# A change to a kernel

A Trainium2 kernel in Tile. Each change is traced through the code before it is run; then its result is given, and at the end why.

## The inputs

From the reference program:

~~~python
D_MODEL = 1024
BATCH = 1
SEQ = 512
DEPTH = 1
CHUNK = 64
N_MEM = 256
EPS = 1e-6
NEG_INF = -1e30
N_NORMS = 6
BRANCH_DIM = D_MODEL // 2
N_BRANCH = 3
HEAD_DIM = 64
A_Q_HEADS = BRANCH_DIM // HEAD_DIM
A_KV_HEADS = 2
A_GROUP = A_Q_HEADS // A_KV_HEADS
A_Q_DIM = A_Q_HEADS * HEAD_DIM
A_KV_DIM = A_KV_HEADS * HEAD_DIM
WINDOW = 128
WINDOW_CHUNKS = WINDOW // CHUNK
ATT_BLOCK = 128
SGU_CHUNK = 128
SGU_GROUPS = 4
SGU_DIM = BRANCH_DIM
SGU_GROUP_DIM = SGU_DIM // SGU_GROUPS
POOL_WINDOWS = (2, 4, 8, 16)
POOL_GROUPS = 4
POOL_DIM = BRANCH_DIM
POOL_GROUP_DIM = POOL_DIM // POOL_GROUPS
IN_SIZES = (A_Q_DIM, A_KV_DIM, A_KV_DIM, SGU_DIM, SGU_DIM, POOL_DIM, N_BRANCH * D_MODEL)
IN_DIM = A_Q_DIM + 2 * A_KV_DIM + 2 * SGU_DIM + POOL_DIM + N_BRANCH * D_MODEL
MEM_HEADS = 4
MEM_HEAD_DIM = 128
MEM_DIM = MEM_HEADS * MEM_HEAD_DIM
D_FF = 4 * D_MODEL
kernel_name = "hybrid_gated_parallel_streaming_trunk"
_drawn_inputs = setup_inputs
def setup_inputs(seed: int = 0) -> dict:
    key = jax.random.key(seed)
    ks = jax.random.split(key, 20)
    f32 = jnp.float32
    def dense(k, shape, fan_in):
        return jax.random.normal(k, shape, f32) * (fan_in ** -0.5)
    return {
        "x": jax.random.normal(ks[0], (BATCH, SEQ, D_MODEL), f32),
        "mem": jax.random.normal(ks[1], (BATCH, N_MEM, D_MODEL), f32),
        "g_norm": 1.0 + 0.1 * jax.random.normal(ks[2], (DEPTH, N_NORMS, D_MODEL), f32),
        "g_mem": 1.0 + 0.1 * jax.random.normal(ks[3], (DEPTH, D_MODEL), f32),
        "w_in": dense(ks[4], (DEPTH, D_MODEL, IN_DIM), D_MODEL),
        "attn_sinks": 0.5 * jax.random.normal(ks[5], (DEPTH, A_Q_HEADS), f32),
        "w_spatial": dense(ks[6], (DEPTH, SGU_GROUPS, SGU_CHUNK, SGU_CHUNK), SGU_CHUNK),
        "b_spatial": 1.0 + 0.1 * jax.random.normal(ks[7], (DEPTH, SGU_GROUPS, SGU_CHUNK), f32),
        "g_sgu": 1.0 + 0.1 * jax.random.normal(ks[8], (DEPTH, SGU_DIM), f32),
        "w_pool": dense(ks[9], (DEPTH, POOL_GROUPS, POOL_GROUP_DIM, POOL_GROUP_DIM), POOL_GROUP_DIM),
        "pool_scale": 1.0 + 0.1 * jax.random.normal(ks[10], (DEPTH, POOL_DIM), f32),
        "w_branch": dense(ks[11], (DEPTH, N_BRANCH, BRANCH_DIM, D_MODEL), BRANCH_DIM),
        "w_out": dense(ks[12], (DEPTH, D_MODEL, D_MODEL), D_MODEL),
        "w_q_mem": dense(ks[13], (DEPTH, D_MODEL, MEM_DIM), D_MODEL),
        "w_kv_mem": dense(ks[14], (DEPTH, D_MODEL, 2 * MEM_DIM), D_MODEL),
        "w_o_mem": dense(ks[15], (DEPTH, MEM_DIM, D_MODEL), MEM_DIM),
        "w_up": dense(ks[16], (DEPTH, D_MODEL, D_FF), D_MODEL),
        "w_down": dense(ks[17], (DEPTH, D_FF, D_MODEL), D_FF),
    }
def setup_inputs(seed=0):
    import zlib
    import numpy as np
    out = dict(_drawn_inputs(seed))
    spreads = {}
    factors = {'attn_sinks': 23.983}
    for name, (base, spread) in spreads.items():
        noise = np.random.default_rng([zlib.crc32(name.encode()), seed]).standard_normal(out[name].shape)
        drawn = base * np.exp(spread * noise) if base else spread * noise
        out[name] = __import__('jax').numpy.asarray(drawn.astype(out[name].dtype))
    for name, factor in factors.items():
        out[name] = (out[name] * factor).astype(out[name].dtype)
    return out
~~~

## The kernel

This version passes the check below. Parts that the changes do not touch are left out, as marked.

~~~python
import math
from contextlib import ExitStack
import numpy as np
import concourse.bass as bass
import concourse.tile as tile
from concourse import mybir
from concourse._compat import with_exitstack
F32 = mybir.dt.float32
F32R = mybir.dt.float32r
AF = mybir.ActivationFunctionType
ALU = mybir.AluOpType
AX = mybir.AxisListType
P = 128
D = 1024
S = 512
NT = S // P
KD = D // P
HALF = 256
M = 256
EPS = 1e-6
NEG = -8e30
NSLOT, NHALF, NBIG = 27, 9, 8
NRING = 6
WARM = 10
NKVQ = 6
LAG = 2
FILL0 = 2
AHEAD = 4
UPK, UP0 = 4, 5
NPAIR = (2, 4, 4, 4)
FIRST = (0, 4, 12, 20, 28)
T_SV = 0
T_SU = T_SV + 4
T_PC = T_SU + 4
T_GATE = T_PC + 4
T_BR = T_GATE + 24
T_OUT = T_BR + 12
T_QM = T_OUT + 8
T_KM = T_QM + 4
T_VM = T_KM + 4
T_OM = T_VM + 4
T_UP = T_OM + 4
T_DN = T_UP + 32
N_W = T_DN + 32
C_ID, C_MA, C_M0, C_RC = 0, 128, 384, 640
C_N = 672
V_G, V_GM, V_PS = 0, 48, 56
V_N = 60
@with_exitstack
def trunk(ctx: ExitStack, tc: tile.TileContext, wkvq, xT, xt0, memT, wst, cst, vec, rows, wsp, wpl, out):
    nc = tc.nc
    tn = ctx.enter_context(tc.tile_pool(name="tn", bufs=1))
    per = ctx.enter_context(tc.tile_pool(name="per", bufs=1))
    wp = ctx.enter_context(tc.tile_pool(name="wp", bufs=1))
    sl = ctx.enter_context(tc.tile_pool(name="sl", bufs=1))
    p1 = ctx.enter_context(tc.tile_pool(name="p1", bufs=1, space=bass.MemoryType.PSUM))
    cp = ctx.enter_context(ExitStack())
    pp = cp.enter_context(tc.tile_pool(name="pp", bufs=7, space=bass.MemoryType.PSUM))
    cs = per.tile([P, C_N], F32, name="cs")
    vc = per.tile([P, 64], F32, name="vc")[:, :V_N]
    ident = cs[:, C_ID:C_ID + P]
    ones = tn.tile([P, 1], F32, name="ones")
    tn.tile([P, 112], F32, name="fill")
    mhalf = tn.tile([P, 4], F32, name="mhalf")
    def slot(name, dt=F32, shape=None):
        return sl.tile(shape or [P, S], dt, name=name, tag="slot", bufs=NSLOT)
    late, extra = [], []
    def half(name):
        return late[1].tile([P, HALF], F32, name=name, tag="half", bufs=NHALF)
    def tiny(name, bufs=3):
        return tn.tile([P, 4], F32, name=name, tag=name, bufs=bufs)
    def pair(name, shape=None):
        return slot(name + "h", F32R, shape), slot(name + "l", F32R, shape)
    def pair_of(pool, name):
        return tuple(pool.tile([P, S], F32R, name=name + z, tag="act", bufs=2 * KD) for z in "hl")
    nbank = [0]
    def bank(name="ps"):
        nbank[0] += 1
        return (pp if nbank[0] % 8 else p1).tile([P, 512], F32, name=name, tag="ps" if nbank[0] % 8 else "t0")
    keep = tc.keep_in_program_order
    def mm(*args, **kw):
        keep(nc.tensor.matmul(*args, **kw))
    def turn(o, i):
        keep(nc.tensor.transpose(o, i, ident))
    wdma = {}
    nparts = [0]
    def parts_of(name, shape=None, at=0):
        nparts[0] += 1
        more = nparts[0] % (NRING + len(extra))
        pool, n = (extra[more], 1) if more < len(extra) else (wp, NRING)
        got = [pool.tile([P, 1024 + P], F32R, name=f"w{c}{name}", tag=f"w{c}", bufs=n) for c in ("hi", "lo")]
        if at is None:
            return got
        got = [z[:, at:at + 1024] for z in got]
        return tuple(z.rearrange("p (a b) -> p a b", a=shape[1]) if shape else z for z in got)
    nraw = [0]
    def wraw(i):
        nraw[0] += 1
        pool = late[0] if len(extra) > 1 and nraw[0] % 2 else wp
        return pool.tile([P, 1024], F32, name=f"wraw{i}", tag="wraw", bufs=2)
    def wtile(i, fence=(), at=0):
        raw, (hi, lo) = wraw(i), parts_of(i, None, at)
        wdma[i] = nc.sync.dma_start(raw, wst[i]).ins
        with ExitStack() as c:
            for ins in fence:
                c.enter_context(tc.issue_after(ins))
            split(hi, lo, raw)
        return hi, lo
    def after(i, dst, src):
        with tc.issue_after(wdma[i]):
            nc.sync.dma_start(dst, src)
    def free(ins):
        return ins
    def split(hi, lo, src, order=free):
        return (order(nc.scalar.copy(hi, src)).ins,
                order(nc.vector.tensor_tensor(lo, src, hi.bitcast(F32), op=ALU.subtract)).ins)
    def split_scaled(hi, lo, src, g, order=free):
        order(nc.scalar.activation(hi, src, AF.Identity, scale=g))
        order(nc.vector.scalar_tensor_tensor(lo, src, g, hi.bitcast(F32), op0=ALU.mult, op1=ALU.subtract))
    def mm3(o, a, b, first, last):
        mm(o, lhsT=a[0], rhs=b[0], start=first, stop=False)
        mm(o, lhsT=a[0], rhs=b[1], start=False, stop=False)
        mm(o, lhsT=a[1], rhs=b[0], start=False, stop=last)
    def blk(w, j, n=P):
        return tuple(z[:, j * n:(j + 1) * n] for z in w)
    def cut(act, lo, hi):
        return tuple(z[:, lo:hi] for z in act)
    def halfcut(hf):
        return hf * HALF, (hf + 1) * HALF
    def gemm(w, act, j0, nk, ps, lo=0, hi=S):
        for k in range(nk):
            mm3(ps, blk(w, j0 + k), cut(act[k], lo, hi), k == 0, k == nk - 1)
    def sqacc(sacc, src, first, n, eng=None, order=free):
        if first:
            order(nc.scalar.activation(sacc, src, AF.Square))
        else:
            sq = half("sq") if n == HALF else slot("sq")
            order(nc.scalar.activation(sq, src, AF.Square))
            order((eng or nc.vector).tensor_tensor(sacc, sacc, sq, op=ALU.add))
    class Rstd:
        def __init__(self, sacc, n, dim=D):
            self.t = n // P
            ps = bank()
            for i in range(self.t):
                mm(ps[:, i:i + 1], lhsT=sacc[:, i * P:(i + 1) * P], rhs=ones, start=True, stop=True)
            ms, self.rs = tiny("ms"), tiny("rs", 4)
            nc.vector.tensor_scalar(ms[:, :self.t], ps[:, :self.t], 1.0 / dim, EPS, op0=ALU.mult, op1=ALU.add)
            nc.gpsimd.tensor_tensor(self.rs[:, :self.t], ms[:, :self.t], mhalf[:, :self.t], op=ALU.pow)
        def spread(self):
            ps = bank()
            for i in range(self.t):
                mm(ps[:, i * P:(i + 1) * P], lhsT=self.rs[:, i:i + 1].broadcast_to([P, P]), rhs=ident,
                   start=True, stop=True)
            return ps[:, :self.t * P]
        def copied(self):
            n = self.t * P
            t = half("rb") if n == HALF else slot("rb")
            self.end = nc.vector.tensor_copy(t, self.spread()).ins
            return t
    with ExitStack() as c1:
        a = c1.enter_context(tc.tile_pool(name="a", bufs=1))
        def whole(name, dt=F32, shape=None):
            return a.tile(shape or [P, 4, HALF], dt, name=name, tag="s", bufs=8)
        rows2 = [a.tile([P, 2, S], F32, name=f"xr{i}", tag="wq", bufs=4) for i in range(4)]
        prob = {0: whole("s0")}
        warm, ps = slot("warm"), bank()
# ... lines 167 to 173 left out
        sink = tn.tile([P, 8], F32, name="sink")
        raw = [(a.tile([P, 4 * S], F32, name=f"rawk{k}", tag="y", bufs=4) if 1 < k < 6 else wraw(f"k{k}"), *parts_of(f"k{k}"))
# ... lines 176 to 186 left out
        for k in range(KD):
            split_scaled(*xg[k], x0[k], vc[:, V_G + k:V_G + k + 1], keep)
            for lo, hi in pieces if not k else [(0, NKVQ * P)]:
                r, h, l = (z[:, lo:hi] for z in raw[k])
                split(h, l, r, keep)
            if k:
                sqacc(sacc, x0[k - 1], k == 1, S, order=keep)
        sqacc(sacc, x0[KD - 1], False, S, order=keep)
        def block(i, w=None, fence=()):
            ps = bank()
            gemm(w or wtile(i, fence), xg, 0, KD, ps)
            return ps
        def scaled(ps, name):
            t = slot(name)
            nc.vector.tensor_tensor(t, ps, rb0, op=ALU.mult)
            return t
# ... lines 203 to 211 left out
        def slot1(name, dt=F32, shape=None):
            return a.tile(shape or [P, S], dt, name=name, tag="slot1", bufs=4)
        kk = slot1("kh", F32R), slot1("kl", F32R)
        split(*kk, scaled(pk, "ks"))
        vh, vl = (slot1(z, F32R, [P, NT, P]) for z in ("vh", "vl"))
        q = []
        for b in range(4):
            q.append(pair(f"q{b}"))
            qend = split(*q[b], scaled(pq[b], f"qs{b}"))
        vs = scaled(pv, "vs")
        def quad(name, dt=F32R):
            return a.tile([P, 4, S], dt, name=name, tag="y", bufs=4)
        yah, yal = quad("yah"), quad("yal")
        nsink = tn.tile([P, 8], F32, name="nsink")
# ... lines 226 to 230 left out
        def products(n):
            ks = max(n - 1, 0) * P
            ps = {(h, bp): bank() for bp in range(2) for h in range(2)}
            for b in range(4):
                for x, y, z in ((0, 0, 0), (0, 1, 1), (1, 0, 2)):
                    for h in range(2):
                        r = slice(h * 64, (h + 1) * 64)
                        mm(ps[h, b // 2][:, b % 2 * 256:(b % 2 + 1) * 256], lhsT=q[b][x][r, n * P:(n + 1) * P],
                           rhs=kk[y][r, ks:ks + 256], start=z == 0, stop=z == 2)
            for h in range(2):
                raws[2 * n + h] = [ps[h, bp] for bp in range(2)]
# ... lines 242 to 260 left out
        def normalised(i):
            es, den, rd = stats[i]
            with tc.high_priority():
                nc.vector.tensor_tensor(den, den, es, op=ALU.add)
                nc.vector.reciprocal(rd, den)
                if i >= len(units) - 2:
                    nc.vector.tensor_tensor(prob[i], prob[i], rd.unsqueeze(2).broadcast_to([P, 4, HALF]), op=ALU.mult)
                    return
            for b in range(4):
                z = prob[i][:, b, :]
                nc.scalar.activation(z, z, AF.Identity, scale=rd[:, b:b + 1])
        def turned(i):
            n, h = units[i]
            ptr[i] = tuple(whole(f"t{i}{z}", F32R, [P, 2, S]) for z in "hl")
            for kb in range(2 if n else 1):
                pt = bank()
                for b in range(4):
                    turn(pt[:, b * P:(b + 1) * P], prob[i][:, b, kb * P:(kb + 1) * P])
                with tc.high_priority():
                    ends[i] = split(*(z[:, kb, :] for z in ptr[i]), pt)
        def mixed(i):
            n, h = units[i]
            r = slice(h * 64, (h + 1) * 64)
            ks = max(n - 1, 0)
            po = bank()
            nb = 2 if n else 1
            for kb in range(nb):
                mm3(po, (vh[:, ks + kb, :], vl[:, ks + kb, :]), tuple(z[:, kb, :] for z in ptr[i]), kb == 0, kb == nb - 1)
            po4 = po[r].rearrange("p (b i) -> p b i", b=4)
            split(yah[r, :, n * P:(n + 1) * P], yal[r, :, n * P:(n + 1) * P], po4)
        def fence(j):
            i = j - FILL0 - AHEAD
            if i >= 0:
                return exps[min(i, len(exps) - 1)], maxed[min(i, len(exps) - 1)]
            return qend if j > 1 else ()
        ssv = tn.tile([P, NT], F32, name="ssv")
        vn, wsv = [], []
        def vgate(t):
            if not wsv:
                wsv.extend(wtile(T_SV + i, fence(8 + i)) for i in range(4))
            ps = bank()
            for k in range(KD):
                mm3(ps, cut(xg[k], t * P, (t + 1) * P), blk(wsv[k // 2], k % 2, 512), k == 0, k == KD - 1)
            vn.append(ps)
        def vgelu(t):
            gv = slot1(f"gv{t}")
            nc.scalar.activation(gv, vn[t], AF.Gelu_apprx_tanh, scale=r0.rs[:, t:t + 1])
            nc.scalar.activation(slot("sq"), gv, AF.Square, accum_out=ssv[:, t:t + 1])
            vn[t] = gv
        c, u = quad("c", F32), quad("u", F32)
        def into(z, g, i, j):
            nc.vector.tensor_tensor(z[:, g, :], block(i, None, fence(j)), rb0, op=ALU.mult)
# ... lines 313 to 327 left out
        for i in range(len(units) + LAG):
            if i == 0:
                for _ in range(FILL0):
                    fill.pop(0)()
            if i < len(units):
                if i % 2 == 0:
# ... lines 334 to 337 left out
            if i >= LAG:
                turned(i - LAG)
            fill.pop(0)()
            if i == 0:
                pt = bank()
                for n in range(NT):
                    turn(pt[:, n * P:(n + 1) * P], vs[:, n * P:(n + 1) * P])
                split(vh, vl, pt.rearrange("p (n c) -> p n c", n=NT))
            if i >= LAG:
                mixed(i - LAG)
# ... lines 348 to 367 left out
        def sub(o, p, q):
            nc.vector.tensor_tensor(o, p, q, op=ALU.subtract)
        def add(o, p, q):
            nc.vector.tensor_tensor(o, p, q, op=ALU.add)
        def mul(o, p, q):
            nc.vector.tensor_tensor(o, p, q, op=ALU.mult)
        def each(y):
            return [tuple(z[:, b, :] for z in y) for b in range(4)]
        ys = {0: each((yah, yal))}
        ncr = tn.tile([P, NT], F32, name="nrs")
        nc.vector.tensor_scalar_mul(ncr, r0.rs, -1.0)
        xs = {i: tuple(whole(f"x{i}{z}", F32R) for z in "hl") for i in (5, 7, 6, 3)}
        def quarters(j):
            lo, hi = rows2[j], rows2[2 + j]
            with tc.issue_after(exps[-1]):
                for i in range(2):
                    for r, k in ((lo, 2 * j + i), (hi, 4 + 2 * j + i)):
                        nc.scalar.activation(r[:, i, :], r[:, i, :], AF.Identity, scale=vc[:, V_G + k:V_G + k + 1])
            a0, a1, b0, b1 = lo[:, :, :HALF], lo[:, :, HALF:], hi[:, :, :HALF], hi[:, :, HALF:]
            def cast(i, src, sign=None):
                h, l = (z[:, 2 * j:2 * j + 2, :] for z in xs[i])
                if sign:
                    split_scaled(h, l, src, sign)
                else:
                    split(h, l, src)
            sub(b1, b1, a1)
            cast(5, b1)
            sub(a1, a0, a1)
            cast(7, a1)
            add(a0, a0, b1)
            cast(6, a0, -1.0)
            sub(b0, a0, b0)
            cast(3, b0)
        def block_of(i, j, tb):
            t = slice(tb * P, (tb + 1) * P)
            if i in xs:
                return tuple(z[:, j, t] for z in xs[i])
            hf, k = {1: (0, j), 2: (0, 4 + j), 4: (1, 4 + j)}[i]
            return tuple(z[:, hf * HALF + tb * P:hf * HALF + (tb + 1) * P] for z in xg[k])
        wq, sg, acc, pss = {}, {}, {}, {}
        def quarter(n, ab, of="wq"):
            got = []
            for pp in range(2):
                t = (a.tile([P, 1024], F32, name=f"wq{ab}", tag="wq", bufs=4) if of == "wq" else wraw(f"q{ab}"))
                nc.sync.dma_start(t, wst[T_GATE + 8 * n + 2 * ab + pp])
                got.append(t)
            return got
        def gathered(n):
            wq[0], wq[1] = quarter(n, 0), quarter(n, 1)
        def plus(q, n, ab):
            for pp in range(2):
                nc.gpsimd.dma_start(q[pp], wst[T_GATE + 8 * n + 2 * ab + pp], accum_op=ALU.add)
        def gready(n, i):
# ... lines 421 to 439 left out
            for pp in range(2):
                w = parts_of(f"g{i}")
                split(*w, src[pp])
                ws.append(w)
            if i == 5:
# ... lines 445 to 449 left out
        GROUP = {1: "y", 6: "y", 7: "y", 4: "y", 5: "z", 3: "z", 2: "x"}
        AT = {1: (0, 0), 2: (0, 0), 6: (0, 1), 3: (0, 1), 7: (1, 1), 4: (1, 0)}
# ... lines 452 to 481 left out
        def bunit(n, cc, t, ws):
            ps = bank()
            for b in range(4):
                mm3(ps, cut(ys[n][b], t * P, (t + 1) * P), cut(ws[b // 2], b % 2 * 512, b % 2 * 512 + 512), b == 0, b == 3)
            if n == 0:
                acc[t, cc] = slot(f"acc{t}{cc}")
                nc.scalar.copy(acc[t, cc], ps)
            else:
                z = sg[t, cc]
                mul(z, z, ps)
                add(acc[t, cc], acc[t, cc], z)
        def bready(n, cc):
            return [wtile(T_BR + 4 * n + 2 * cc + p) for p in range(2)]
        def spatial():
            yb = quad("ybh"), quad("ybl")
            ys[1] = each(yb)
            for g in range(4):
                ps = bank()
                for n in range(NT):
                    mm(ps[:, n * P:(n + 1) * P], lhsT=vn[n][:, g * P:(g + 1) * P], rhs=wsT[:, g, :], start=True, stop=True)
                t = slot(f"sp{g}")
                nc.vector.tensor_tensor(t.rearrange("p (n i) -> p n i", n=NT), ps.rearrange("p (n i) -> p n i", n=NT),
                                        bsp[:, g:g + 1, :].broadcast_to([P, NT, P]), op=ALU.add)
                mul(t, t, u[:, g, :])
                split(*ys[1][g], t)
        def pooled():
            ps = [bank() for _ in range(4)]
            for g in range(4):
                mm(ps[g], lhsT=wpool[:, g, :], rhs=c[:, g, :], start=True, stop=True)
            yc = quad("ych"), quad("ycl")
            ys[2] = each(yc)
            for g in range(4):
                split_scaled(*ys[2][g], ps[g], vc[:, V_PS + g:V_PS + g + 1])
# ... lines 515 to 531 left out
        G = [1, 5, 2, 6, 7, 4, 3]
        steps = [("B", 0, 0), ("B", 0, 1), ("S",), ("P",)] + [("G", 0, i) for i in G] + [("G", 1, i) for i in G] + [
            ("B", 1, 0), ("B", 1, 1)] + [("G", 2, i) for i in G] + [("E", 0), ("E", 1)]
        got = {}
        def prepare(st):
            if st == ("B", 0, 1):
                quarters(0)
                for t in range(NT):
                    nc.vector.scalar_tensor_tensor(vn[t], vn[t], rsv[:, t:t + 1], gsg, op0=ALU.mult, op1=ALU.mult)
            if st == ("S",):
                quarters(1)
                gathered(0)
            if st[0] == "B":
                return bready(*st[1:])
            if st[0] == "G":
                return gready(*st[1:])
            if st[0] == "E":
                return bready(2, st[1])
        for n in range(-2, len(steps)):
            if n + 2 < len(steps):
                got[n + 2] = prepare(steps[n + 2])
            if n < 0:
                continue
            st = steps[n]
            if st[0] == "B":
                for t in range(NT):
# ... lines 558 to 562 left out
            if st[0] == "G":
                gproduct(*st[1:], got[n])
        e = got[len(steps) - 2], got[len(steps) - 1]
        for t, cc in ((0, 0), (0, 1), (1, 0), (1, 1), (2, 0), (3, 0), (2, 1), (3, 1)):
            bunit(2, cc, t, e[cc])
            if (t, cc) == (2, 0):
                merged(0)
    late.append(ctx.enter_context(tc.tile_pool(name="late", bufs=1)))
    x, xend = {}, {}
    def gvec(i, k):
        return vc[:, V_G + i * KD + k:V_G + i * KD + k + 1]
    def rstd(ss, name):
        ms, rs = tiny("ms")[:, 0:1], tiny(name, NT)[:, 0:1]
        nc.vector.scalar_tensor_tensor(ms, ss[:, 0:1], EPS, ss[:, 1:2], op0=ALU.add, op1=ALU.add)
        nc.gpsimd.tensor_tensor(rs, ms, mhalf[:, 0:1], op=ALU.pow)
        return rs
    def squares(ss, c, src):
        nc.scalar.activation(slot("sq"), src, AF.Square, scale=1.0 / 32, accum_out=ss[:, c:c + 1])
    def residual(t, ss, yg):
        rs = rstd(ss, "ry")
        for c in range(2):
            xend[t] = nc.vector.scalar_tensor_tensor(x[t][c], yg[c], rs, x[t][c], op0=ALU.mult, op1=ALU.add).ins
    def factor(t):
        ss = tiny("sx")
        for c in range(2):
            squares(ss, c, x[t][c])
        return rstd(ss, "rx")
# ... lines 590 to 603 left out
    with ExitStack() as c2:
        m = c2.enter_context(tc.tile_pool(name="m", bufs=1))
        late.append(m)
        def big(name, dt=F32, shape=None):
            return m.tile(shape or [P, 4, HALF], dt, name=name, tag="big", bufs=NBIG)
# ... lines 609 to 612 left out
        def fetched(k):
            mt[k] = half(f"mt{k}")
            nc.gpsimd.dma_start(mt[k], memT[k * P:(k + 1) * P, :])
        def memory(k):
            if k + 4 < KD:
                fetched(k + 4)
            split_scaled(*mx[k], mt[k], vc[:, V_GM + k:V_GM + k + 1])
            sqacc(ssm, mt[k], k == 0, M, nc.gpsimd)
        for k in range(4):
            fetched(k)
        def grow(name, at):
            g = big(name, F32, [P, 1024])
            nc.gpsimd.dma_start(g, rows[0:1, at:at + 1024].broadcast_to([P, 1024]))
            return g
# ... lines 627 to 629 left out
        def projected(c, t):
            ps = bank()
            for k in range(KD):
                mm3(ps, cut(mg[k], t * P, (t + 1) * P), blk(wout[c, k // 2], k % 2, 512), k == 0, k == KD - 1)
            if c == 0:
                sss[t] = tiny("sy", NT)
            squares(sss[t], c, ps)
            ygs[t, c] = slot("yg") if c else yg0[t // 2][:, t % 2, :]
            mul(ygs[t, c], ps, g1[:, c * 512:(c + 1) * 512])
            if c:
                residual(t, sss[t], (ygs[t, 0], ygs[t, 1]))
        xm = [pair_of(m, f"xm{k}") for k in range(KD)]
        for c in range(2):
            for p in range(4):
                wout[c, p] = wtile(T_OUT + 4 * c + p)
            if not c:
                extra.append(late[0])
# ... lines 647 to 666 left out
        def keys(h):
            ps = bank()
            gemm(wtile(T_KM + h, (), 16), mx, 0, KD, ps[:, :M], 0, M)
            t = half("kt")
            nc.vector.tensor_tensor(t, ps[:, :M], rbm, op=ALU.mult)
            kend.append(split(*(z[:, h % 2, :] for z in km[h // 2]), t))
        by_channel(0, xm, 2)
        for h in range(4):
# ... lines 675 to 679 left out
        rsc = [tn.tile([P, NT], F32, name=f"rsc{i}") for i in range(2)]
# ... lines 681 to 684 left out
        def act(name, shape=None, dt=F32R):
            return m.tile(shape or [P, S], dt, name=name, tag="act", bufs=2 * KD)
        def queries(*hs):
            w, ps = [wtile(T_QM + h) for h in hs], [bank() for h in hs]
            for k in range(KD):
                for z, p in zip(w, ps):
                    mm3(p, blk(z, k), xm[k], k == 0, k == KD - 1)
            for h, p in zip(hs, ps):
                qm[h] = pair(f"qm{h}")
                qend[h] = split(*qm[h], p)
        def mscores(h):
            sx[h] = [bank() for _ in range(2)]
# ... lines 697 to 710 left out
        def values(t):
            if not wvm:
                wvm.extend(wtile(T_VM + i, ()) for i in range(4))
            ps = bank()
            for k in range(KD):
                mm3(ps, cut(mx[k], t * P, (t + 1) * P), blk(wvm[k // 2], k % 2, 512), k == 0, k == KD - 1)
            vm[t] = pair(f"vm{t}")
            split_scaled(*vm[t], ps, rm.rs[:, t:t + 1])
        def mturned(h):
            for kb in range(2):
                pt = bank()
                for t in range(NT):
                    turn(pt[:, t * P:(t + 1) * P], sx[h][t // 2][:, t % 2, kb * P:(kb + 1) * P])
                ptm[h, kb] = (act(f"p{h}{kb}h"), act(f"p{h}{kb}l")) if h < 2 else pair(f"p{h}{kb}")
                split(*ptm[h, kb], pt)
        def mmixed(h):
            po = bank()
            for kb in range(2):
                mm3(po, cut(vm[kb], h * P, (h + 1) * P), ptm[h, kb], kb == 0, kb == 1)
            om[h] = act(f"om{h}h"), act(f"om{h}l")
            oend[h] = split(*om[h], po)
        values(0)
        for h in range(3):
# ... lines 734 to 736 left out
        queries(3)
        wom = {i: wtile(T_OM + i, qend[1 + i // 2]) for i in (0, 2)}
        mscores(2)
        mturned(0)
# ... lines 741 to 747 left out
        g3 = grow("g3", 3080)
        xf = [pair(f"xf{k}") for k in range(KD)]
        wom.update({i: wtile(T_OM + i, oend[0]) for i in (1, 3)})
        pso = {}
        def attention(t, p):
            if p == 0:
                pso[t] = [bank() for _ in range(2)]
            for c in range(2):
                for h in range(2 * p, 2 * p + 2):
                    mm3(pso[t][c], cut(om[h], t * P, (t + 1) * P), blk(wom[2 * c + p], h % 2, 512), h == 0, h == 3)
            if p == 0:
                return
            ss, yg = tiny("sy", NT), big(f"yo{t}", F32, [P, 2, S])
            for c in range(2):
                squares(ss, c, pso[t][c])
                mul(yg[:, c, :], pso[t][c], g3[:, c * 512:(c + 1) * 512])
            residual(t, ss, (yg[:, 0, :], yg[:, 1, :]))
        attention(0, 0)
        mmixed(2)
        mmixed(3)
        attention(1, 0)
        attention(0, 1)
        attention(1, 1)
        attention(2, 0)
        attention(2, 1)
        by_channel(0, xf, 4)
        attention(3, 0)
        attention(3, 1)
    with ExitStack() as c3:
        f = c3.enter_context(tc.tile_pool(name="f", bufs=1))
        dr = c3.enter_context(tc.tile_pool(name="dr", bufs=1, space=bass.MemoryType.DRAM))
        rel = {}
        def sub(o, p, q):
            nc.vector.tensor_tensor(o, p, q, op=ALU.subtract)
        def add(o, p, q):
            nc.vector.tensor_tensor(o, p, q, op=ALU.add)
        def block_of(i):
            r = i // 2
            if r not in rel:
                rel[r] = f.tile([P, 2, S], F32, name=f"r{r}", tag="r", bufs=5)
            return rel[r]
        def relu2(ps, i, lo, hi):
            z = block_of(i)[:, i % 2, lo:hi]
            nc.scalar.activation(z, ps[:, :hi - lo], AF.Relu)
            nc.scalar.activation(z, z, AF.Square)
        def whole(name):
            return f.tile([P, 1024], F32, name=name, tag="q", bufs=4)
        qs = {}
        def tiles_of(g, ab):
            n = NPAIR[g] // 2
            at = T_DN + FIRST[g] + (2 * ab[0] + ab[1]) * n
            return range(at, at + n)
        def loads(g, *quarters):
            for ab in quarters:
                qs[g, ab] = []
                for pp, i in enumerate(tiles_of(g, ab)):
                    q = wraw(f"q{ab}") if ab[0] else whole(f"q{ab[0]}{ab[1]}")
                    qs[g, ab].append(q)
                    wdma[i] = nc.sync.dma_start(q, wst[i]).ins
                    if ab == (0, 1):
                        nc.gpsimd.dma_start(q, wst[tiles_of(g, (1, 1))[pp]], accum_op=ALU.add)
        wup = [wtile(T_UP + i, oend[2 + i // 2] if i < 4 else (), 16) for i in range(UP0)]
        pss = [bank() for _ in range(UPK)]
        for k in range(KD):
            for j in range(UPK):
                mm3(pss[j][:, :HALF], blk(wup[j], k), cut(xf[k], 0, HALF), k == 0, k == KD - 1)
        for i in range(UPK):
            relu2(pss[i], i, 0, HALF)
        by_channel(1, xf, 4)
        for j in range(UPK, UP0):
            ps = bank()
            gemm(wup[j], xf, 0, KD, ps[:, :HALF], 0, HALF)
            relu2(ps, j, 0, HALF)
        loads(0, (0, 0), (0, 1))
        pools = {"t0": p1}
        def held(name):
            return pools.get(name, pools.get("")).tile([P, 512], F32, name=name, tag=name)
        for j in range(UP0):
            ps = held("t0") if j == UP0 - 1 else bank()
            gemm(wup[j], xf, 0, KD, ps[:, :HALF], HALF, S)
            relu2(ps, j, HALF, S)
        cp.close()
        pools[""] = c3.enter_context(tc.tile_pool(name="p3", bufs=1, space=bass.MemoryType.PSUM))
        extra.append(f)
        xd = dr.tile([S, D], F32, name="xd")
        for t in range(NT):
            for c in range(2):
                nc.sync.dma_start(xd[t * P:(t + 1) * P, c * 512:(c + 1) * 512], x[t][c])
        rq, rq32 = (tn.tile([P, NT], F32, name=z) for z in ("rq", "rq32"))
        for t in range(NT):
            rx = factor(t)
            nc.vector.tensor_tensor(rq[:, t:t + 1], rx, rx, op=ALU.mult)
        nc.vector.tensor_scalar_mul(rq32, rq, 1.0 / 32)
        def up(i, w):
            ps = held("t0")
            gemm(w, xf, 0, KD, ps)
            relu2(ps, i, 0, S)
        xs = {5: [cut(xf[j], HALF, S) for j in range(4)]}
        def quarters():
            def joined(hf, c, t):
                for j in range(4):
                    h, l = cut(xf[4 * c + j], *halfcut(hf))
                    add(t[:, j, :], h.bitcast(F32), l.bitcast(F32))
                return t
            def room(name, tag, bufs):
                return f.tile([P, 4, HALF], F32, name=name, tag=tag, bufs=bufs)
            def new(i):
                h, l = (f.tile([P, 4, HALF], F32R, name=f"xs{i}{z}", tag="xs", bufs=6) for z in "hl")
                xs[i] = [(h[:, j, :], l[:, j, :]) for j in range(4)]
                return h, l
            def seventh(src):
                h, l = new(7)
                z = slot("xs7", F32R)
                xs[7][0] = z[:, :HALF], z[:, HALF:]
                split(*xs[7][0], src[:, 0, :])
                split(h[:, 1:, :], l[:, 1:, :], src[:, 1:, :])
            f.tile([P, 112], F32, name="shift", tag="shift", bufs=1)
            a21, a22 = joined(1, 0, room("x21", "s", 2)), joined(1, 1, room("x22", "q", 4))
            sub(a22, a22, a21)
            a11 = joined(0, 0, room("x11", "q", 4))
            sub(a21, a11, a21)
            seventh(a21)
            add(a11, a11, a22)
            split_scaled(*new(6), a11, -1.0)
            for j in range(4):
                for part in cut(xf[4 + j], *halfcut(0)):
                    sub(a11[:, j, :], a11[:, j, :], part.bitcast(F32))
            split(*new(3), a11)
            def last():
                for j in range(4):
                    split(*xs[5][j], a22[:, j, :])
            return last
        def two_ready(i):
            w0, w1 = (wraw(T_UP + i + j) for j in range(2))
            for j, w in enumerate((w0, w1)):
                nc.sync.dma_start(w, wst[T_UP + i + j])
            r, l = slice(0, 512), slice(512, 1024)
            got = {}
            def cast(p, src, part, at):
                got[p] = cut(part, at, at + 512)
                split(*got[p], src)
            part = [z[:, :1056].rearrange("p (a b) -> p a b", a=2)[:, :, :512] for z in parts_of("u1", None, None)]
            split(*part, w0.rearrange("p (a b) -> p a b", a=2))
            got[2], got[1] = (tuple(z[:, n, :] for z in part) for n in range(2))
            add(w0[:, l], w0[:, l], w1[:, l])
            part = parts_of("u5", None, None)
            cast(5, w0[:, l], part, 16)
            add(w1[:, l], w1[:, l], w1[:, r])
            add(w0[:, l], w0[:, l], w1[:, r])
            cast(6, w0[:, l], part, 640)
            part = parts_of("u7")
            split(*part, w1)
            got[3], got[7] = cut(part, 0, 512), cut(part, 512, 1024)
            add(w0[:, r], w0[:, l], w0[:, r])
            cast(4, w0[:, r], parts_of("u4", None, None), 16)
            return got
        def two(i, ws):
            z = block_of(i)
            c11, c12, c21, c22 = (z[:, c, h * HALF:(h + 1) * HALF] for h in range(2) for c in range(2))
            xa = {1: [cut(xf[k], 0, HALF) for k in range(4)], 2: [cut(xf[4 + k], 0, HALF) for k in range(4)],
                  4: [cut(xf[4 + k], HALF, S) for k in range(4)], **xs}
            y, x2, z5 = (held(n)[:, :HALF] for n in (("v0", "t1")[i // 2 % 2], "t0", "v1"))
            def one(p, ps):
                first = p in (1, 2, 5)
                for k in range(4):
                    w1, a1 = blk(ws[p], k), xa[p][k]
                    for n, (q1, q2) in enumerate(((0, 0), (0, 1), (1, 0))):
                        mm(ps, lhsT=w1[q1], rhs=a1[q2], start=first and k == 0 and n == 0, stop=k == 3 and n == 2,
                           skip_group_check=not first)
            one(1, y)
            nc.scalar.copy(c11, y)
            one(5, z5)
            nc.scalar.copy(c22, z5)
            one(2, x2)
            add(c11, c11, x2)
            nc.scalar.activation(c11, c11, AF.Relu)
            nc.scalar.activation(c11, c11, AF.Square)
            one(6, y)
            nc.scalar.copy(c12, y)
            one(3, z5)
            add(c12, c12, z5)
            def seventh():
                one(7, y)
                add(c22, c22, y)
                nc.scalar.activation(z[:, 1, :], z[:, 1, :], AF.Relu, scale=-1.0)
                nc.scalar.activation(z[:, 1, :], z[:, 1, :], AF.Square)
            def fourth():
                one(4, y)
                nc.scalar.activation(c21, y, AF.Relu)
                nc.scalar.activation(c21, c21, AF.Square)
            return seventh, fourth
        acc, sums = {}, {}
        def halves(g, a):
            at = FIRST[g] + a * NPAIR[g]
            return tuple([rel[(at + j) // 2][:, :, h * HALF:(h + 1) * HALF] for j in range(0, NPAIR[g], 2)] for h in range(2))
        def parts(g, src, name):
            act = parts_of(f"a{name}", [P, 4, HALF])
            for j, z in enumerate(src):
                hi, lo = (z[:, 2 * j:2 * j + 2, :] for z in act)
                if name == 6:
                    split_scaled(hi, lo, z, -1.0)
                else:
                    split(hi, lo, z)
            return act
        def ready(g, i):
            def new(name):
                t = f.tile([P, 4, HALF], F32, name=name, tag="s", bufs=2)
                sums[g, name] = [t[:, j:j + 2, :] for j in range(0, NPAIR[g], 2)]
                return sums[g, name]
            def each(op, *of):
                for z in zip(*of):
                    op(*z)
            def plus(ab, of):
                for q, i in zip(qs[g, ab], tiles_of(g, of)):
                    nc.gpsimd.dma_start(q, wst[i], accum_op=ALU.add)
            a0, a1 = halves(g, 0)
            if i == 1:
                first, second = a0, (0, 0)
# ... lines 966 to 979 left out
            if i == 2:
                first, second = b0, (1, 0)
            if i in (2, 3):
                loads(g, second)
            act, ws = parts(g, first, i), []
            if i == 5:
                each(add, first, first, a0)
                each(sub, new("s3"), a0, a1)
            for q in qs[g, second]:
                w = parts_of(f"b{i}")
                split(*w, q)
                ws.append(w)
            if i in (1, 5, 6):
                plus((0, 0), {1: (0, 1), 5: (1, 1), 6: (1, 0)}[i])
            return act, ws
        BANKS = {1: "y", 7: "y", 6: "y", 4: "y", 5: "z", 3: "z", 2: "y"}
        ADDED = {1: ((0, 0, 1),), 6: ((0, 1, -1),), 7: ((1, 1, -1),), 4: ((1, 0, 1),),
                 5: ((1, 1, -1),), 3: ((0, 1, -1),), 2: ((0, 0, 1),)}
        banks = {}
        def product(g, i, act, ws, between=None):
            for tb in range(2):
                name = BANKS[i] + str(tb)
                new = i in (1, 5, 2)
                if new:
                    banks[name] = held(name)
                ps = banks[name]
                for j in range(NPAIR[g]):
                    if between and tb and not j:
                        between[0]()
                    w1, w2 = tuple(z[:, j, tb * P:(tb + 1) * P] for z in act), cut(ws[j // 2], j % 2 * 512, j % 2 * 512 + 512)
                    for n, (q1, q2) in enumerate(((0, 0), (0, 1), (1, 0))):
                        mm(ps, lhsT=w1[q1], rhs=w2[q2], start=new and j == 0 and n == 0,
                           stop=j == NPAIR[g] - 1 and n == 2, skip_group_check=not new)
                for hf, c, sign in ADDED[i]:
                    if (hf, c, tb) not in acc:
                        acc[hf, c, tb] = slot(f"c{hf}{c}{tb}")
                        nc.scalar.activation(acc[hf, c, tb], ps, AF.Identity, scale=float(sign))
                    else:
                        (add if sign > 0 else sub)(acc[hf, c, tb], acc[hf, c, tb], ps)
            if between:
                between[1]()
        xt, gy, eh = {}, [], []
        def down(act, ws):
            finish = None
            for t in range(NT):
                hf, tb = divmod(t, 2)
                got, last = [], t == NT - 1
                order = keep if t >= NT - 2 else free
                for lo, hi in ((0, 512), (512, 896), (896, 1024)) if last else ((0, 512), (512, 1024)):
                    n, c = hi - lo, lo // 512
                    ps = held(("v0", "v1", "y0", "y1", "z0", "z1", "t0", "t1", "v0")[2 * t + len(got)])[:, :n]
                    for j in range(4):
                        mm3(ps, cut(act[j], t * P, (t + 1) * P), cut(ws[j], lo, hi), j == 0, j == 3)
                    yv = acc[hf, c, tb][:, lo - 512 * c:hi - 512 * c]
                    if hi == D:
                        gain(t, got[0], order)
                    order(nc.vector.tensor_tensor(yv, yv, ps, op=ALU.add))
                    s2 = tiny("s2")[:, 0:1]
                    nc.scalar.activation(slot("sq")[:, :n], yv, AF.Square, scale=rq32[:, t:t + 1], accum_out=s2)
                    got.append((lo, hi, yv, slot("yg")[:, :n], s2))
                    if finish and lo == 0:
                        finish()
                finish = ended(t, got, order)
            finish()
        def gain(t, part, order):
            lo, hi, yv, yg, _ = part
            c = lo // 512
            order(nc.vector.scalar_tensor_tensor(yg, yv, rq[:, t:t + 1], gy[c][:, lo - 512 * c:hi - 512 * c],
                                                 op0=ALU.mult, op1=ALU.mult))
        def ended(t, got, order):
            rs, ms = tiny("rst", 2)[:, 0:1], tiny("m2")[:, 0:1]
            order(nc.vector.scalar_tensor_tensor(ms, got[0][4], EPS, got[1][4], op0=ALU.add, op1=ALU.add))
            gain(t, got[1], order)
            if len(got) > 2:
                m2, ms = ms, tiny("m2")[:, 0:1]
                order(nc.vector.tensor_tensor(ms, got[2][4], m2, op=ALU.add))
            nc.gpsimd.tensor_tensor(rs, ms, mhalf[:, 0:1], op=ALU.pow)
            if len(got) > 2:
                gain(t, got[2], order)
            def finish():
                for lo, hi, yv, yg, _ in got:
                    order(nc.vector.scalar_tensor_tensor(yv, yg, rs, xt[t][:, lo:hi], op0=ALU.mult, op1=ALU.add))
                    if hi % 512 == 0:
                        hf, tb = divmod(t, 2)
                        nc.sync.dma_start(out[t * P:(t + 1) * P, hi - 512:hi], acc[hf, hi // 512 - 1, tb])
            return finish
        steps = [("M", 0, 1), ("U", 5), ("M", 0, 5), ("V", 6), ("M", 0, 6), ("M", 0, 7), ("M", 0, 3)]
        for g in range(1, 4):
            u = FIRST[g] + 4
            steps += [("V", u), ("M", g - 1, 4), ("M", g - 1, 2), ("V", u + 2), ("M", g, 1), ("V", u + 4), ("M", g, 5), ("V", u + 6),
                      ("M", g, 6), ("M", g, 7), ("M", g, 3)]
        steps += [("M", 3, 4), ("M", 3, 2)]
        steps += [("D",)]
        def prepare(st):
            if st[0] == "U":
                return wtile(T_UP + st[1])
            if st[0] == "V":
                return two_ready(st[1])
            if st[0] == "D":
                gy.extend(slot(f"gy{c}") for c in range(2))
                for c in range(2):
                    nc.sync.dma_start(gy[c], rows[0:1, 1032 + c * 512:1032 + (c + 1) * 512].broadcast_to([P, 512]))
                ws = [wtile(T_DN + FIRST[4] + j) for j in range(4)]
                for t in range(NT):
                    xt[t] = whole(f"xt{t}")
                    nc.sync.dma_start(xt[t], xd[t * P:(t + 1) * P, :])
                return ws
            if st[0] == "M":
                g, i = st[1:]
                got = ready(g, i)
                if i == 4 and g < 3:
                    loads(g + 1, (0, 0), (0, 1))
                return got
        got, rest = {}, None
        for n in range(2):
            got[n] = prepare(steps[n])
        fifth = quarters()
        for n, st in enumerate(steps):
            if st[0] == "U":
                up(st[1], got.pop(n))
                if all(z[0] != "U" for z in steps[n + 1:]):
                    fifth()
            elif st[0] == "V":
                rest = two(st[1], got.pop(n))
            elif st[0] == "M":
                product(st[1], st[2], *got.pop(n), rest)
                if rest and steps[n - 1][1] >= FIRST[4]:
                    for j in range(2):
                        i = steps[n - 1][1] + j
                        eh.append(pair(f"e{i}"))
                        split(*eh[-1], rel[i // 2][:, j, :])
                rest = None
            else:
                down(eh, got.pop(n))
            if n + 2 < len(steps):
                got[n + 2] = prepare(steps[n + 2])
def _stationary(w, cols):
    k = w.shape[0] // P
    return [np.ascontiguousarray(w[:, c].reshape(k, P, P).transpose(1, 0, 2)).reshape(P, k * P) for c in cols]
def _stream(w_in, w_branch, w_out, w_q_mem, w_kv_mem, w_o_mem, w_up, w_down):
    r = np.arange
    blocks = lambda o, n: [r(o + i * P, o + (i + 1) * P) for i in range(n)]
    heads = [np.concatenate([r(b * 64, b * 64 + 64), r((4 + b) * 64, (4 + b) * 64 + 64)]) for b in range(4)]
    moving = lambda w: [np.ascontiguousarray(w[2 * i * P:2 * (i + 1) * P].reshape(2, P, 512).transpose(1, 0, 2))
                        .reshape(P, 1024) for i in range(4)]
    two = lambda w, k, c: np.concatenate([w[(k + j) * P:(k + j + 1) * P, c * 512:(c + 1) * 512] for j in range(2)], axis=1)
    t = moving(w_in[:, 1280:1792])
    t += _stationary(w_in, blocks(768, 4))
    t += _stationary(w_in, blocks(1792, 4))
    for n in range(3):
        w = w_in[:, 2304 + n * D:2304 + (n + 1) * D]
        t += [two(w, 4 * a + 2 * p, c) for a in range(2) for c in range(2) for p in range(2)]
    for n in range(3):
        wb = w_branch[n]
        if n == 0:
            wb = wb[np.concatenate(heads)]
        t += [two(wb, 2 * p, c) for c in range(2) for p in range(2)]
    t += [two(w_out, 2 * p, c) for c in range(2) for p in range(4)]
    t += _stationary(w_q_mem, blocks(0, 4))
    t += _stationary(w_kv_mem, blocks(0, 4))
    t += moving(w_kv_mem[:, 512:])
    t += [two(w_o_mem, 2 * p, c) for c in range(2) for p in range(2)]
    t += _stationary(w_up, blocks(0, 6))
    t += _stationary(np.roll(w_up, D // 2, 0), blocks(6 * P, 26))
    t += [two(w_down, FIRST[g] + NPAIR[g] * a + 2 * p, c) for g in range(4) for a in range(2) for c in range(2)
          for p in range(NPAIR[g] // 2)]
    t += [w_down[i * P:(i + 1) * P] for i in range(FIRST[4], 32)]
    return np.stack(t)
def _first(w_in):
    r = np.arange
    heads = [np.concatenate([r(b * 64, b * 64 + 64), r((4 + b) * 64, (4 + b) * 64 + 64)]) for b in range(4)]
    return np.ascontiguousarray(w_in[:, np.concatenate([r(512, 768)] + heads)]).reshape(KD, P, NKVQ * P)
def _constants():
    c = np.zeros((P, C_N), np.float32)
    c[:, C_ID:C_ID + P] = np.eye(P)
    q = np.arange(P)[:, None] // 64
    k = np.arange(256)[None, :] // 64
    c[:, C_MA:C_MA + 256] = np.where((k <= q + 2) & (k >= q), 0.0, NEG)
    c[:, C_M0:C_M0 + 256] = np.where(k <= q, 0.0, NEG)
    c[:, C_RC:C_RC + 16] = 1.0 / (np.arange(16) + 1.0)
    return c
def kernel(**inputs):
    import concourse.bacc as bacc
    from concourse.bass_utils import run_bass_kernel_spmd
    v = {k: np.asarray(a) for k, a in inputs.items()}
    cols = lambda a: a.reshape(-1, P).T
    w = {k: v[k][0] for k in ("w_in", "w_branch", "w_out", "w_q_mem", "w_kv_mem", "w_o_mem", "w_up", "w_down")}
    arrays = {
        "wkvq": _first(w["w_in"]),
        "xT": np.ascontiguousarray(v["x"][0].T),
        "xt0": np.ascontiguousarray(v["x"][0]),
        "memT": np.ascontiguousarray(v["mem"][0].T),
        "wst": _stream(**w),
        "cst": _constants(),
        "vec": np.ascontiguousarray(np.concatenate(
            [cols(v["g_norm"][0]), cols(v["g_mem"][0]), cols(v["pool_scale"][0])], axis=1)),
        "rows": np.concatenate([v["attn_sinks"][0], v["b_spatial"][0].reshape(-1), v["g_sgu"][0],
                                v["g_norm"][0, 5], v["g_norm"][0, 1], v["g_norm"][0, 3]])[None, :],
        "wsp": np.ascontiguousarray(v["w_spatial"][0].transpose(2, 0, 1)),
        "wpl": np.ascontiguousarray(v["w_pool"][0].transpose(1, 0, 2)),
    }
    nc = bacc.Bacc("TRN2", target_bir_lowering=False, num_devices=1, dynamic_dma_scratch_size=8192)
    args = [nc.dram_tensor(k, a.shape, mybir.dt.from_np(a.dtype), kind="ExternalInput").ap()
            for k, a in arrays.items()]
    args.append(nc.dram_tensor("out", (S, D), F32, kind="ExternalOutput").ap())
    with tile.TileContext(nc) as tc:
        trunk(tc, *args)
    r = run_bass_kernel_spmd(nc, [arrays], core_ids=[0])
    return r.results[0]["out"][None]
~~~

## The check

Each version is built for the chip and then run in the instruction-level simulator with its race detector on. The run must end, and the outputs must be finite and agree with the reference within bounds. A version can fail by a data race, a semaphore race, a deadlock, NaN or inf, wrong values, a read of memory that it has not written, or a refusal by the build. The simulator fills memory that was never written with NaN and refuses most reads of bytes that still belong to an earlier tile. Tile gives a tile its slot at its first write; tiles of one tag take their slots in the order in which the code first writes them, while other ready work may be reordered; a deadlock over slots is found when the kernel is built. The race detector takes semaphore waits and drains, with what follows from them, as order. Queue order serves between TensorE's matmuls and transposes, except in the row-tile case below; on another engine it does not order a compute instruction's write after an earlier compute instruction's read, whatever the distance. It also counts as data races, when nothing orders them, two engines on one PSUM bank and 32-partition quadrant, reads included; two matmuls from different row tiles of one tiling mode into one bank and quadrant; and two Pool instructions in which different Q7 cores both read or both write the same 16 partitions, the cores being counted from each operand's start partition. A wait on an engine's compute instruction covers its earlier compute instructions. Most reads of SBUF or PSUM bytes last written under another tensor's name are refused, padding included.

## Change 1, to the kernel above

~~~diff
--- before.py
+++ after.py
@@ -26,7 +26,7 @@
 LAG = 2
 FILL0 = 2
 AHEAD = 4
-UPK, UP0 = 4, 5
+UPK, UP0 = 4, 4
 NPAIR = (2, 4, 4, 4)
 FIRST = (0, 4, 12, 20, 28)
 T_SV = 0
@@ -838,10 +838,6 @@
             rx = factor(t)
             nc.vector.tensor_tensor(rq[:, t:t + 1], rx, rx, op=ALU.mult)
         nc.vector.tensor_scalar_mul(rq32, rq, 1.0 / 32)
-        def up(i, w):
-            ps = held("t0")
-            gemm(w, xf, 0, KD, ps)
-            relu2(ps, i, 0, S)
         xs = {5: [cut(xf[j], HALF, S) for j in range(4)]}
         def quarters():
             def joined(hf, c, t):
@@ -864,6 +860,8 @@
             f.tile([P, 112], F32, name="shift", tag="shift", bufs=1)
             a21, a22 = joined(1, 0, room("x21", "s", 2)), joined(1, 1, room("x22", "q", 4))
             sub(a22, a22, a21)
+            for j in range(4):
+                split(*xs[5][j], a22[:, j, :])
             a11 = joined(0, 0, room("x11", "q", 4))
             sub(a21, a11, a21)
             seventh(a21)
@@ -873,10 +871,6 @@
                 for part in cut(xf[4 + j], *halfcut(0)):
                     sub(a11[:, j, :], a11[:, j, :], part.bitcast(F32))
             split(*new(3), a11)
-            def last():
-                for j in range(4):
-                    split(*xs[5][j], a22[:, j, :])
-            return last
         def two_ready(i):
             w0, w1 = (wraw(T_UP + i + j) for j in range(2))
             for j, w in enumerate((w0, w1)):
@@ -1063,7 +1057,7 @@
                         hf, tb = divmod(t, 2)
                         nc.sync.dma_start(out[t * P:(t + 1) * P, hi - 512:hi], acc[hf, hi // 512 - 1, tb])
             return finish
-        steps = [("M", 0, 1), ("U", 5), ("M", 0, 5), ("V", 6), ("M", 0, 6), ("M", 0, 7), ("M", 0, 3)]
+        steps = [("M", 0, 1), ("M", 0, 5), ("V", 4), ("M", 0, 6), ("V", 6), ("M", 0, 7), ("M", 0, 3)]
         for g in range(1, 4):
             u = FIRST[g] + 4
             steps += [("V", u), ("M", g - 1, 4), ("M", g - 1, 2), ("V", u + 2), ("M", g, 1), ("V", u + 4), ("M", g, 5), ("V", u + 6),
@@ -1071,8 +1065,6 @@
         steps += [("M", 3, 4), ("M", 3, 2)]
         steps += [("D",)]
         def prepare(st):
-            if st[0] == "U":
-                return wtile(T_UP + st[1])
             if st[0] == "V":
                 return two_ready(st[1])
             if st[0] == "D":
@@ -1093,13 +1085,9 @@
         got, rest = {}, None
         for n in range(2):
             got[n] = prepare(steps[n])
-        fifth = quarters()
+        quarters()
         for n, st in enumerate(steps):
-            if st[0] == "U":
-                up(st[1], got.pop(n))
-                if all(z[0] != "U" for z in steps[n + 1:]):
-                    fifth()
-            elif st[0] == "V":
+            if st[0] == "V":
                 rest = two(st[1], got.pop(n))
             elif st[0] == "M":
                 product(st[1], st[2], *got.pop(n), rest)
@@ -1139,8 +1127,8 @@
     t += _stationary(w_kv_mem, blocks(0, 4))
     t += moving(w_kv_mem[:, 512:])
     t += [two(w_o_mem, 2 * p, c) for c in range(2) for p in range(2)]
-    t += _stationary(w_up, blocks(0, 6))
-    t += _stationary(np.roll(w_up, D // 2, 0), blocks(6 * P, 26))
+    t += _stationary(w_up, blocks(0, 4))
+    t += _stationary(np.roll(w_up, D // 2, 0), blocks(4 * P, 28))
     t += [two(w_down, FIRST[g] + NPAIR[g] * a + 2 * p, c) for g in range(4) for a in range(2) for c in range(2)
           for p in range(NPAIR[g] // 2)]
     t += [w_down[i * P:(i + 1) * P] for i in range(FIRST[4], 32)]
~~~

### Trace

1. The hunks, in the diff's order.
 - `UPK, UP0 = 4, 4`: one fewer tile in the half-width up loops. `wup` has four entries, and the loop `range(UPK, UP0)` is empty. It touches tags `w*`, `wraw`, `ps`, `t0` and `r`.
 - `up` is deleted. It used bank `t0` and one whole-width block of `rel[2]`.
 - `quarters` now splits `a22` into `xs[5]` (that is, `xf[j][:, HALF:S]`, j 0..3) directly after `sub(a22, a22, a21)`. The deferred `last` is gone.
 - `steps` opens `M1, M5, V4, M6, V6, M7, M3` for group 0, where it opened `M1, U5, M5, V6, M6, M7, M3`.
 - `prepare` loses its U branch, `quarters()` returns nothing that is used, and the loop loses its U arm.
 - `_stream`: up blocks 0..3 are plain, and blocks 4..31 are built from `np.roll(w_up, D // 2, 0)`.

2. Weights. `two_ready(4)` reads `wst[T_UP + 4]` and `wst[T_UP + 5]`, and both now come from the rolled list. Its layout matches that of tiles 6 and up: got[2] and got[1] come from the first tile's halves. The counts are 4 + 28 = 32, the same as 6 + 26, so `T_DN` still points at w_down. This closes.

3. Up loops. `wup` is tiles 0..3, and `oend[2 + i // 2]` uses keys 2 and 3, both set by `mmixed`. The first half runs four `pss` banks. In the second, j = 0..2 use `bank()` and j = 3 = UP0 - 1 uses `held("t0")` from p1, which survives `cp.close()`. `rel[0]` and `rel[1]` receive both halves. Tiles 4 and 5 now come from `two(4)`, whose `block_of(4)` is `rel[2]`: c11 and c12 are written on token half 0, c21 and c22 on half 1. Group 1 starts at FIRST[1] = 4 and is first read by M(1,1), after V4, V6, V8 and V10. Nothing is unwritten here.

4. Does the early split into `xs[5]` destroy data still needed? It overwrites token half 1 of `xf[0..3]`. The earlier readers are the second-half gemms for tiles 0..3 and `joined(1, 0)`, both before it in the code, so Tile orders the write after them. Later readers in the printed lines are `joined(0, ...)` (half 0), `xa[1]` and `xa[2]` (half 0) and `xa[4]` (xf[4+k], half 1). With `up(5)` gone, nothing needs the old half.

5. Preparation order. `for n in range(2): got[n] = prepare(steps[n])` runs before `quarters()`. The old second entry was U5, a plain `wtile`; M(0,5) was prepared at n = 0, after `quarters()`. The new second entry is M(0,5), so `ready(0, 5)` now precedes `quarters()` in the code. Which tags do the two share?

6. Tag "s" has two slots: `f.tile([P, 4, HALF], F32, name=name, tag="s", bufs=2)` in `ready`, and `room("x21", "s", 2)` in `quarters`.
 - Old first-write order: x21, then group 0's sums. x21 ends at `seventh(a21)`, which needs no sum, so the next tile gets its slot.
 - New first-write order: the sums that `ready(0, 5)` makes, then x21.

7. How many sums does `ready(0, 5)` make? One is printed: `each(sub, new("s3"), a0, a1)`. The other is `first` for i = 5, whose origin is among the lines left out of `ready`. The printed `each(add, first, first, a0)` updates it in place to A22 - A21 + A11, by analogy with `quarters`, where block 5 is a22 - a21. Writing it over the rel block of A22 would spoil product 4: `xa` gives A22 for 4 in the sister routine, and M(g,4) comes after M(g,5). So `first` is most likely a second `new(...)` tile, which fills both slots. This rests partly on unprinted lines.

8. When do those two slots free? The sums are kept for later products: `ready(0, 6)` is prepared at n = 1, `ready(0, 7)` (index 5) at n = 3 and `ready(0, 3)` (index 6) at n = 4. a0 - a1 matches block 7 in `quarters` (`sub(a21, a11, a21)`, then `seventh`), so s3 lives until the cast of `ready(0, 7)`. The in-place tile serves 6, and block 3 is derived from it in `quarters`, so it probably lives until `ready(0, 3)`.

9. Can the cast of `ready(0, 7)` run without x21? Its `parts_of` slots come from eight pairs: NRING = 6 plus the two entries printed being appended to `extra` (late[0] and f).
 - Requests in order: M1 2, M5 2, V4 4 (u1, u5, u7, u4), M6 2, V6 4, M7 2. M7's are the 15th and 16th.
 - Eight of the first fourteen must be released first. M1 and M5 give four.
 - M6's two are released by product M6, which follows `two(4)` in kept TensorE order, and V4's four are released only by `two(4)` and its tail.
 - `two(4)` runs `one(1, y)`, then `one(5, z5)`, which reads `xs[5]`. Even u1 is held until `one(2, x2)`, after `one(5)`.
 - `xs[5]` comes from `a22`, after `sub(a22, a22, a21)`, which needs x21 written.

10. The cycle: x21 waits for an "s" slot; s3's slot waits for the cast of `ready(0, 7)`; that cast waits for weight slots; those wait for `two(4)`; `two(4)` waits for `xs[5]`; `xs[5]` waits for x21. By the other sum, `ready(0, 3)` asks for weight slots later still, so it closes the same way. First-write order within the tag forbids x21 going ahead of the sums. The remaining escape is an unprinted detail of `ready`: a sum held outside tag "s", or the in-place tile ending at `ready(0, 6)`, whose two slots come from M1 and need no V4.

11. Remaining places. Tag "q" has four slots: group 0's `loads` takes two (NPAIR[0] // 2 = 1 each), and x22 and x11 take the other two, as before. Tag "xs" is unchanged with six. PSUM names are unchanged: t0, t1, v0, v1, y0, y1, z0, z1, eight banks. V4 has i // 2 % 2 = 0 and takes v0; V6 takes t1. `rest` passes from V4 to M6 and from V6 to M7, and `steps[n - 1][1]` is then 4 or 6, below 28. Tag "r" has five slots, and early blocks rel[0] to rel[3] fit. These raise no fault.

12. Weighing. Arithmetic, weight layout and banks hold. The one strong fault is the inverted order on tag "s": x21 is now queued behind sums that are consumed only after V4, while V4 needs x21. It would hold on every schedule and be met when the kernel is built, as a slot deadlock. The doubt left is the unprinted origin and lifetime of the block-5 sum. The forecast is a deadlock.

Verdict before the run: it deadlocks (chance of passing: 13 in 100).

### Result

The version deadlocked.

~~~text
DeadlockException: Deadlock detected!
Tile q00_5048 (needed by I-5049, InstDMACopy from kernel.py::806) is waiting for a slot of tag 'q' of pool 'f' (bufs=4); all of that tag's slots are held by q00_4412, q01_4414, x11_4624, x22_4610.
Tile wrawq(1, 0)_5129 (needed by I-5130, InstDMACopy from kernel.py::806) is waiting for a slot of tag 'wraw' of pool 'wp' (bufs=2); all of that tag's slots are held by wraw79_4797, wraw80_5000.
Tile x21_4605 (needed by I-4606, InstTensorTensor from kernel.py::783) is waiting for a slot of tag 's' of pool 'f' (bufs=2); all of that tag's slots are held by s1_4590, s3_4597.
Tile whiu1_5004 (needed by I-5006, InstTensorCopy from kernel.py::115) is waiting for a slot of tag 'whi' of pool 'f' (bufs=1); all of that tag's slots are held by whiu1_4800.
Tile wraw81_5001 (needed by I-5003, InstDMACopy from kernel.py::877) is waiting for a slot of tag 'wraw' of pool 'late' (bufs=2); all of that tag's slots are held by wraw78_4796, wrawq(1, 1)_4947.
Tile whib3_4953 (needed by I-4955, InstTensorCopy from kernel.py::115) is waiting for a slot of tag 'whi' of pool 'late' (bufs=1); all of that tag's slots are held by whib6_4720.
Tile whiu7_4813 (needed by I-4815, InstTensorCopy from kernel.py::115) is waiting for a slot of tag 'whi' of pool 'wp' (bufs=6); all of that tag's slots are held by whia6_4716, whiu1_4676, whiu4_4694, whiu5_4681, whiu5_4805, whiu7_4689.
If the tiles on a line above must be live at the same time, raise bufs= for their tag or give some of them another tag.
  line 1173, in kernel: with tile.TileContext(nc) as tc:
~~~

## Trying a fix

Step 10 found this cycle: the message shows x21_4605 waiting on tag 's' (bufs=2), held by s1_4590 and s3_4597, and whiu7_4813 on the weights. A repair must write x21 before both sums, as formerly, so quarters() belongs between the two initial prepare calls.

~~~diff
--- before.py
+++ after.py
@@ -1086,5 +1086,6 @@
         for n in range(2):
             got[n] = prepare(steps[n])
-        quarters()
+            if n == 0:
+                quarters()
         for n, st in enumerate(steps):
             if st[0] == "V":
~~~

x21 takes its 's' slot first and ends at seventh(a21), which needs neither sum, so s3 can follow and xs[5] no longer waits for two(4). The new risk is a hidden shortage of weight pairs: V4, M6, V6 ask for ten while eight exist. Group 1's V10, M1, V12 asks for the same ten, and each wait ends in an earlier step. Tags 'q', 'r' and 'xs' keep their counts. A pass is likely, with left-out lines of ready as the doubt. Chance of passing: 83 in 100.

The patched version passed the check.

The run confirms that writing x21 before M(0,5)'s sums removes the deadlock at the build, and the simulator then finds no fault; the patched version was not run on a chip. It keeps the whole change and only puts M(0,5)'s preparation behind `quarters()`. "before both sums" asks too much: ahead of s3 would do. "the same ten" is false: M(1,1) takes three pairs, so V10, M1, V12 ask for eleven. A third "s" slot would be another repair; whether it fits in SBUF was not tested.

## Why change 1 failed

The deciding rule stands under "The check": tiles of one tag are first written in code order, so x21 may not pass a sum that the code writes earlier, however ready its inputs are. In the passing kernel U5 stood second in `steps`. The loop before `quarters()` therefore prepared only M(0,1) and a plain `wtile`, and M(0,5) followed at n = 0, with x21 already first in its tag.

On a chip. The build stops while the instructions are being ordered, so no program exists and nothing reaches a chip.

The trace in hindsight. The forecast of a deadlock was right, and steps 5 to 10 decided it by the true cause. The message settles where the block-5 sum is held: s1 and s3 fill both slots. How long each sum lives still rests on left-out lines of `ready` and on the analogy with `quarters`, as in steps 7 and 8.

Step 3 is false in "first read by M(1,1), after V4, V6, V8 and V10": `ready(1, 1)` already reads up tiles 4 to 7, which are `rel[2]` and `rel[3]`, through `halves` and `parts`, and it is prepared after M(0,2), ahead of `two(10)`. This is harmless, since V4 and V6 write those tiles. Step 4's list of later readers leaves out `cut(xf[4 + j], *halfcut(0))`, which reads token half 0 and so changes nothing.

Step 9 holds but looks further than needed. The jam is already at the thirteenth weight request, V6's u7: four released, eight held. In the patched version that request ends its wait in `two(4)`, which can now run.

To carry over. When a schedule change moves a step into the preparations done before a shared set-up routine, list the first writes of every tag both use in the new code order, and check that, where the tag has too few slots for all of them at once, no tile that must wait for a slot is needed to release the tiles that hold them.
